# A change to a kernel

A Trainium2 kernel in Tile. Each change is traced through the code before it is run; then its result is given, and at the end why.

## The inputs

From the reference program:

~~~python
D_MODEL = 1024
BATCH = 1
SEQ = 512
DEPTH = 2
DN_HEADS = 8
DN_HEAD_DIM = 128
DN_WIDTH = DN_HEADS * DN_HEAD_DIM
DN_CONV = 4
DN_CHUNK = 64
SWA_Q_HEADS = 16
SWA_KV_HEADS = 2
SWA_HEAD_DIM = 64
SWA_GROUP = SWA_Q_HEADS // SWA_KV_HEADS
SWA_WIDTH = SWA_Q_HEADS * SWA_HEAD_DIM
SWA_KV_WIDTH = SWA_KV_HEADS * SWA_HEAD_DIM
WINDOW = 128
SWA_BLOCK = 128
ROPE_THETA = 500000.0
ROPE_DIM = SWA_HEAD_DIM // 4
D_FF = 2816
FFN_CONV = 3
EPS = 1e-6
IN_SIZES = (3 * DN_WIDTH, DN_WIDTH, DN_HEADS, DN_HEADS, SWA_WIDTH, SWA_KV_WIDTH, SWA_KV_WIDTH, D_MODEL, D_MODEL)
IN_TOTAL = 4 * DN_WIDTH + 2 * DN_HEADS + SWA_WIDTH + 2 * SWA_KV_WIDTH + 2 * D_MODEL
DEPTH_2 = 1
CHUNK = 64
LEFT_CHUNKS = 8
BAND_CHUNKS = LEFT_CHUNKS + 1
BAND = BAND_CHUNKS * CHUNK
N_HEADS = 8
HEAD_DIM = 64
ATTN_WIDTH = N_HEADS * HEAD_DIM
MAX_REL = 128
N_REL = CHUNK + MAX_REL
ATTN_SCALE = 1.0 / math.sqrt(HEAD_DIM)
NEG_INF = -1e30
SSM_WIDTH = 512
SSM_GROUP = 16
SSM_GROUPS = SSM_WIDTH // SSM_GROUP
def setup_inputs(seed=0):
    out = dict(first_inputs(seed))
    for name, value in second_inputs(seed + 1).items():
        if name != "x":
            out[name + "_2"] = value
    return out
def setup_inputs(seed=0):
    import zlib
    import numpy as np
    out = dict(_drawn_inputs(seed))
    spreads = {}
    factors = {'norm_mix': 4.42,
     'dn_norm': 6.836,
     'swa_q_norm': 8.0,
     'swa_k_norm': 8.0,
     'swa_sinks': 4.686,
     'norm_ffn': 2.903,
     'ffn_conv_b': 4.975,
     'norm_gain_2': 8.0,
     'rel_bias_2': 8.0,
     'ssm_a_re_2': 64.0,
     'ssm_a_im_2': 64.0,
     'ssm_log_dt_2': 64.0,
     'ssm_b_re_2': 64.0,
     'ssm_b_im_2': 64.0,
     'ssm_c_re_2': 64.0,
     'ssm_c_im_2': 64.0,
     'b_glu_2': 60.488,
     'gate_bias_2': 45.395,
     'final_gain_2': 7.925}
    for name, (base, spread) in spreads.items():
        noise = np.random.default_rng([zlib.crc32(name.encode()), seed]).standard_normal(out[name].shape)
        drawn = base * np.exp(spread * noise) if base else spread * noise
        out[name] = __import__('jax').numpy.asarray(drawn.astype(out[name].dtype))
    for name, factor in factors.items():
        out[name] = (out[name] * factor).astype(out[name].dtype)
    return out
~~~

## The kernel

This version passes the check below. Parts that the changes do not touch are left out, as marked.

~~~python
from contextlib import ExitStack, contextmanager
import numpy as np
import concourse.bass as bass
import concourse.tile as tile
from concourse import mybir
F32 = mybir.dt.float32
F32R = mybir.dt.float32r
I32 = mybir.dt.int32
AF = mybir.ActivationFunctionType
ALU = mybir.AluOpType
AX = mybir.AxisListType
ADD, SUB, MUL, MAX, MIN = ALU.add, ALU.subtract, ALU.mult, ALU.max, ALU.min
D = 1024
T = 512
DEPTH = 2
NH = 8
# ... lines 17 to 28 stand in the diff
PI2_B = 0.0019350051879882812
PI2_C = 3.019916050561733e-07
RND = 12582912.0
# ... lines 32 to 35 left out
W_GB, W_BG, W_D, W_AR, W_AI, W_DT, W_NG, W_N = 0, 16, 24, 28, 44, 60, 76, 84
V_CONV, V_DNN, V_FC, V_FCB = 0, 96, 97, 97 + 66
V_ADA = V_FCB + 22
# ... lines 39 to 49 stand in the diff
        self.p_raw = pool("raw", 3)
        self.p_hi = pool("whi", 3)
        self.p_lo = pool("wlo", 3)
        self.p_h = pool("h", 2)
        self.p_b4 = pool("b4", 8)
        self.p_qk = pool("qk", 4)
        self.p_t2 = pool("t2", 5)
        self.p_t1 = pool("t1", 3)
        self.p_ts = pool("ts", 2)
        self.p_row = pool("row", 1)
        self.dram = pool("dram", 1, space=bass.MemoryType.DRAM)
        self.mod = [self.dram.tile([1, D], F32, name="mod%d" % i, tag="mod%d" % i, bufs=1) for i in range(2 * DEPTH)]
# ... lines 62 to 69 stand in the diff
    @contextmanager
    def on(self, lane):
        old, self.lane = self.lane, lane
        yield
        self.lane = old
    def b4(self, name, shape=(128, 1024), dt=F32, lane=None):
        lane = lane or self.lane
        return self.p_b4.tile(list(shape), dt, name=name, tag=lane + "4", bufs={"f": 8, "x": 6}[lane])
    def t2(self, name, shape=(128, 512), dt=F32):
        return self.p_t2.tile(list(shape), dt, name=name, tag=self.lane + "2", bufs={"f": 5, "x": 2}[self.lane])
    def t1(self, name, shape=(128, 256), dt=F32):
        return self.p_t1.tile(list(shape), dt, name=name, tag="t1")
    def ts(self, name, n, dt=F32, bufs=None):
        size, bufs = next(c for c in {"f": ((8, 18), (16, 14), (32, 9), (96, 2)), "x": ((8, 18),)}[self.lane] if n <= c[0])
        t = self.p_ts.tile([128, size], dt, name=name, tag=self.lane + "c%d" % size, bufs=bufs)
        return t if n == size else t[:, 0:n]
    def S(self, name, shape=(128, 512), dt=F32):
        return self.pss.tile(list(shape), dt, name=name, tag=self.lane + "s")
    def Gp(self, name, shape=(128, 512)):
        return self.psg.tile(list(shape), F32, name=name, tag="g")
    def tt(self, out, a, b, op, eng=None):
        return (eng or self.V).tensor_tensor(out=out, in0=a, in1=b, op=op)
    def stt(self, out, a, s, b, op0, op1):
        return self.V.scalar_tensor_tensor(out=out, in0=a, scalar=s, in1=b, op0=op0, op1=op1)
    def tsc(self, out, a, s1, op0, s2=None, op1=None):
        if op1 is None:
            return self.V.tensor_scalar(out=out, in0=a, scalar1=s1, scalar2=None, op0=op0)
        return self.V.tensor_scalar(out=out, in0=a, scalar1=s1, scalar2=s2, op0=op0, op1=op1)
    def act(self, out, a, f, **kw):
        return self.A.activation(out, a, f, **kw)
    def mm(self, out, l, r, start=True, stop=True):
        return self.PE.matmul(out, l, r, start=start, stop=stop)
    def tr(self, out, a):
        return self.PE.transpose(out, a, self.ident if a.dtype == F32 else self.ident_r)
    def dump(self, name, ap):
        if name in self.dbg:
            d = self.dbg[name]
            self.SP.dma_start(out=d, in_=ap)
    def setup(self):
# ... lines 109 to 111 left out
        self.SP.dma_start(out=c[:, 0:128], in_=io["cst"][:, 0:128])
# ... lines 113 to 119 left out
        self.V.tensor_copy(self.ones_r, one.broadcast_to([128, 128]))
# ... lines 121 to 124 left out
        self.A.dma_start(out=cc, in_=io["ccol"])
# ... lines 126 to 130 left out
        self.vec = self.const.tile([128, DEPTH, V_N], F32, name="vec")
        self.A.dma_start(out=self.vec, in_=io["vec"])
    def setup_rest(self):
        io = self.io
        self.SP.dma_start(out=self.cst[:, 128:], in_=io["cst"][:, 128:])
        self.ident_r = self.const.tile([128, 128], F32R, name="ident_r")
        self.V.tensor_copy(self.ident_r, self.ident)
        self.tri_r = self.const.tile([128, 128], F32R, name="tri_r")
        self.V.tensor_copy(self.tri_r, self.tri)
        self.mprev_i = self.const.tile([128, 128], I32, name="mprev_i")
        self.SP.dma_start(out=self.mprev_i, in_=io["csti"])
        self.neg = self.const.tile([128, 1], F32, name="neg")
        self.V.memset(self.neg, -1e30)
        self.rows = self.const.tile([128, DEPTH, R_N], F32, name="rows")
        self.SP.dma_start(out=self.rows, in_=io["rowp"].partition_broadcast(128))
        pos = self.const.tile([128, 4], I32, name="pos")
        self.SP.dma_start(out=pos, in_=io["pos"])
        posf = self.const.tile([128, 4], F32, name="posf")
        self.V.tensor_copy(posf, pos)
# ... lines 150 to 169 left out
    def rsqrt(self, out, x, n, scale, eps, name, on_pool=False):
# ... lines 171 to 178 left out
        for _ in range(3):
# ... lines 180 to 183 left out
    def split(self, raw, n, eng=None):
        hi = self.p_hi.tile([128, 1024], F32R, name="whi", tag="whi")
        lo = self.p_lo.tile([128, 1024], F32R, name="wlo", tag="wlo")
        self.act(hi[:, :n], raw[:, :n], AF.Copy)
        self.tt(lo[:, :n], raw[:, :n], hi[:, :n].bitcast(F32), SUB, eng)
        return hi, lo
    def chunk(self, parts, kk, n, eng=None):
# ... lines 191 to 193 left out
        for w in parts:
            c = w.shape[1]
            self.SP.dma_start(out=v[:, :, o:o + c], in_=w.rearrange("(k p) c -> p k c", p=128))
            o += c
        hi, lo = self.split(raw, kk * n, eng)
        self.step()
        return self.views(hi, lo, kk, n)
    @staticmethod
    def views(hi, lo, kk, n):
        f = lambda t: t[:, :kk * n].rearrange("p (k c) -> p k c", k=kk)
        return f(hi), f(lo)
    def gemm_f(self, w, c0, act, consume, ntile=2, parts=None, split=False):
        kt = len(act)
        for g in range(ntile // 2):
            ps = [self.Gp("gf") for _ in range(2)]
            c = c0 + g * 256
            cols = [(c, 256)] if parts is None else [(p, 128) for p in parts]
            m = 2 if (w.tensor.name, c, 0) in self.pre else 4
            groups = [(k0, min(m, kt - k0)) for k0 in range(0, kt, m)]
            def load(k0, n):
                if (w.tensor.name, c, k0) in self.pre:
                    return self.pre.pop((w.tensor.name, c, k0))
                return self.chunk([w[k0 * 128:(k0 + n) * 128, p:p + m] for p, m in cols], n, 256)
            def mms(k0, n, hi, lo, ts):
                for ct in range(2):
                    o = slice(ct * 128, ct * 128 + 128)
                    for k in range(n):
                        ah, al = act[k0 + k]
# ... lines 222 to 228 stand in the diff
                    for a in ch:
                        mms(*a, ts)
            else:
# ... lines 232 to 235 left out
    def gemm_t(self, parts, act, consume, step=2, last=2):
        kt = len(act)
        n = sum(p.shape[1] for p in parts)
        ps = [self.Gp("gt") for _ in range(4)]
        groups = [(k0, min(step, kt - k0)) for k0 in range(0, kt, step)]
        def mms(t, k0, m, hi, lo):
            o = slice(t * 128, t * 128 + 128)
            for k in range(m):
                ah, al = act[k0 + k]
# ... lines 245 to 251 stand in the diff
            if i >= len(groups) - last:
                held.append((k0, m, hi, lo))
                continue
            for t in range(4):
                mms(t, k0, m, hi, lo)
# ... lines 257 to 260 left out
    def later(self, gen, rate=1):
        self.bg.append([gen, rate])
    def step(self):
# ... lines 264 to 267 left out
        if q:
            for _ in range(q[0][1]):
                try:
                    self.whole = next(q[0][0]) == "whole"
                except StopIteration:
                    q.pop(0)
                    break
    def drain(self):
# ... lines 276 to 301 stand in the diff
        for k in range(8):
            raw = self.p_raw.tile([128, 1024], F32, name="raw", tag="raw")
            self.SP.dma_start(out=raw, in_=self.io["w_ada"][l, k * 128:k * 128 + 128, o])
            if k:
                self.stt(acc, raw, self.cc[:, k:k + 1], acc, MUL, ADD)
            else:
                self.tsc(acc, raw, self.cc[:, 0:1], MUL)
            yield
        return acc
    def ada_col(self, l, part, acc, q):
        ps = self.S("ada", (128, 4, 128))
        for f in range(4):
            self.tr(ps[:, f], acc[:, (4 * q + f) * 128:(4 * q + f + 1) * 128])
        d = self.modc[:, l, part // 3, part % 3, 4 * q:4 * q + 4]
        self.V.tensor_reduce(out=d, in_=ps, op=ADD, axis=AX.X)
        c = V_ADA + 8 * part + 4 * q
        self.tt(d, d, self.vec[:, l, c:c + 4], ADD)
        if part % 3 == 1:
            c = V_NORM + 8 * (part // 3) + 4 * q
            self.stt(d, d, 1.0, self.vec[:, l, c:c + 4], ADD, MUL)
    def mod_cols(self, l, parts):
        for p in parts:
            acc = yield from self.ada_acc(l, p)
            for q in range(2):
                self.ada_col(l, p, acc, q)
            yield
    def mod_gate(self, l, part):
        acc = yield from self.ada_acc(l, part)
        hi, lo = self.split(acc, D)
        r, b = acc[0:1], acc[64:65]
        self.G.dma_start(out=b, in_=self.io["b_ada"][l:l + 1, part * D:part * D + D])
        for h in range(2):
            ps = self.S("ada")
            o = slice(h * 512, h * 512 + 512)
            self.mm(ps[0:1], self.ones_r[:, 0:1], hi[:, o], start=True, stop=False)
# ... lines 337 to 340 left out
        self.G.dma_start(out=self.mod[2 * l + part // 3], in_=r)
# ... lines 342 to 344 left out
        self.G.dma_start(out=a, in_=src.partition_broadcast(128))
# ... lines 346 to 354 left out
        self.G.tensor_scalar(out=s, in0=ss[:, 0:1], scalar1=ss[:, 1:2], scalar2=EPS, op0=ADD, op1=ADD)
        self.tt(s, s, self.mhalf[:, 0:1], ALU.pow, self.G)
        return s
    def norm_half(self, xn, t, q, a, b, h):
        ps = self.S("ntr", (128, 4, 128))
# ... lines 360 to 362 left out
        for f in range(4):
            c = slice(4 * q + f, 4 * q + f + 1)
            if f % 2:
                self.act(v[:, f], ps[:, f], AF.Identity, scale=a[:, c], bias=0.0 if b is None else b[:, c])
            elif b is None:
# ... lines 368 to 371 left out
        hi, lo = h[0][:, q * 4:q * 4 + 4, o], h[1][:, q * 4:q * 4 + 4, o]
        self.act(hi, v, AF.Copy)
        self.tt(lo, v, hi.bitcast(F32), SUB)
# ... lines 375 to 380 left out
    def first_norm(self, x0):
# ... lines 382 to 385 left out
        for t in range(4):
            m = self.b4("xm", lane="f")
            self.act(m, xs[t], AF.Square, accum_out=ss[:, t:t + 1])
# ... lines 389 to 391 left out
        def apply(q, acc):
            f2 = slice(2 * q, 2 * q + 2)
            with self.on("x"):
                ps = self.S("ada", (128, 2, 2))
            for part in range(2):
# ... lines 397 to 404 stand in the diff
                ps = self.S("ntr", (128, 2, 2, 128))
                v = self.t2("xn", (128, 2, 2, 128))
                for f in range(2):
                    for i in range(2):
                        self.tr(ps[:, f, i], xs[t + i][:, (2 * q + f) * 128:(2 * q + f) * 128 + 128])
                for f in range(2):
                    a, b = (self.modc[:, 0, 0, i, 2 * q + f:2 * q + f + 1] for i in (1, 0))
                    if f or q < 3:
                        self.act(v[:, f], ps[:, f], AF.Identity, scale=a, bias=b)
# ... lines 414 to 416 left out
                hi, lo = (x[:, f2, o].rearrange("p f (t c) -> p f t c", t=2) for x in h)
                self.act(hi, v, AF.Copy)
                self.tt(lo, v, hi.bitcast(F32), SUB)
        last = None
        for q in range(4):
            acc = self.t2("acc", (128, 2, 256))
            for k2 in range(4):
                raw = self.b4("wa", (128, 2, 2, 256), lane="x")
                for j in range(2):
                    k = 2 * k2 + j
                    self.SP.dma_start(out=raw[:, j], in_=self.io["w_ada"][0, k * 128:k * 128 + 128, 0:2 * D]
                                      .rearrange("p (a c) -> p a c", a=2)[:, :, q * 256:q * 256 + 256])
                    if k:
                        self.stt(acc, raw[:, j], self.cc[:, k:k + 1], acc, MUL, ADD)
                    else:
                        self.tsc(acc, raw[:, j], self.cc[:, 0:1], MUL)
                    if q and k == 2:
                        apply(q - 1, last)
            for c in (1024, 0):
                self.pre[w.tensor.name, c, 2 * q] = self.chunk([w[q * 256:q * 256 + 256, c:c + 256]], 2, 256, self.G)
            last = acc
        apply(3, last)
# ... lines 439 to 442 left out
    def conv(self, l, ps, ti, out):
        w = lambda j: self.vec[:, l, V_CONV + ti * 4 + j:V_CONV + ti * 4 + j + 1]
        acc = self.t2("cacc")
        self.act(acc, ps, AF.Copy, scale=w(3))
        for j in (2, 1, 0):
            s = 3 - j
            self.stt(acc[:, s:], ps[:, 0:T - s], w(j), acc[:, s:], MUL, ADD)
        th = self.t2("cth")
        self.act(th, acc, AF.Tanh, scale=0.5)
        self.stt(out, th, 1.0, acc, ADD, MUL)
    def dn_scalars(self, l, hact):
# ... lines 454 to 464 left out
        self.SP.dma_start(out=self.kvd, in_=kv.rearrange("p a h t d -> p a (h t d)"))
# ... lines 466 to 470 left out
        self.V.reciprocal(z, z)
# ... lines 472 to 483 left out
        ps = self.S("gsc", (128, 3, 32))
# ... lines 485 to 494 left out
        self.dn = dict(g=[v(a.bitcast(F32)) for a in g2], beta=v(bt), egc=v(e[:, 0:32]), edec=v(e[:, 32:64]), egl=v(e[:, 64:96]), neg=v(ne))
        self.dump("dn_g", x)
        self.dump("dn_e", e)
    def decays(self, b):
        dn, hs = self.dn, slice(2 * b, 2 * b + 2)
        rg = [self.b4("rg", (128, 8, 128), F32R) for _ in range(2)]
# ... lines 501 to 511 left out
    def delta_front(self, l, b, hact):
# ... lines 513 to 516 left out
        qk = [self.p_qk.tile([128, 2, T], F32, name="qk", tag="qk") for _ in range(2)]
# ... lines 518 to 521 left out
        def take(which):
            def f(h, ps):
                self.conv(l, ps, (8, 0)[which] + 2 * b + h, qk[h][:, which])
                tp = self.S("qktr", (128, 4, 128))
                for c in range(4):
                    self.tr(tp[:, c], qk[h][:, which, c * 128:c * 128 + 128])
                for c in range(4):
                    self.act(junk, tp[:, c], AF.Square, accum_out=s4[:, which, h, c:c + 1])
                if which == 0:
                    kr = self.t2("kraw", (128, 4, 128))
                    self.act(kr, tp, AF.Copy)
                    kps.append(kr)
# ... lines 534 to 572 left out
    def delta_z(self, l, b, hact):
        w = self.io["w_in"][l]
        sz = []
        def take_z(h, ps):
# ... lines 577 to 580 left out
            sz.append(z)
        self.gemm_f(w, 3072 + 256 * b, hact, take_z)
        return sz
# ... lines 584 to 591 stand in the diff
        for c in range(4):
            o = slice(c * 128, c * 128 + 128)
            kq = None
# ... lines 595 to 619 left out
            if c < 3:
                ns = self.p_t1.tile([128, 2, 128], F32, name="st", tag="st", bufs=2)
                for h in range(2):
                    if c:
                        self.stt(ns[:, h], st[:, h], dn["egl"][:, 2 * b + h, c:c + 1], os[:, 1, h], MUL, ADD)
                    else:
                        self.V.tensor_copy(ns[:, h], os[:, 1, h])
# ... lines 627 to 636 left out
        for h in range(2):
            for c in range(4):
                u = 4 * h + c
                self.act(junk, ot[:, h, c], AF.Square, accum_out=os_[:, u:u + 1])
# ... lines 641 to 643 left out
        self.rsqrt(orr, s2, 8, 1.0 / 128, EPS, "on")
        self.tt(orr, orr, sig, MUL)
        v3 = lambda a: a.rearrange("p (h t) -> p h t", h=2)
# ... lines 647 to 654 stand in the diff
                self.tr(tp[:, c], ot[:, h, c])
            of = self.t2("of")
            self.stt(of, tp.rearrange("p a b -> p (a b)"), self.vec[:, l, V_DNN:V_DNN + 1], sz[h], MUL, MUL)
            self.G.dma_start(out=odn[:, 2 * b + h], in_=of)
            yield
    def substitute(self, ua):
        s1 = lambda n, shape: self.p_t1.tile(list(shape), F32, name=n, tag="s1", bufs=5)
        nd = self.dram.tile([8, 8, 16, 16], F32, name="nd", tag="nd", bufs=2)
        for b in range(8):
            o = slice(b * 16, b * 16 + 16)
            self.SP.dma_start(out=nd[:, b].rearrange("u j i -> j u i"), in_=ua[o, :, 0, o])
        pn = s1("pn", (64, 16, 16))
        self.SP.dma_start(out=pn, in_=nd.rearrange("u b j i -> (u b) j i"))
# ... lines 668 to 671 left out
        for i in range(1, 16):
            tmp = s1("xt", (64, 16, 16))[:, :i, :i]
            self.tt(tmp, x.rearrange("p j c -> p c j")[:, :i, :i], pn[:, :i, i].unsqueeze(1).broadcast_to([64, i, i]), MUL)
            self.V.tensor_reduce(out=x[:, i, 0:i], in_=tmp, op=ADD, axis=AX.X)
        xd = self.dram.tile([8, 8, 16, 16], F32, name="xd", tag="xd", bufs=2)
        self.SP.dma_start(out=xd.rearrange("u b i c -> (u b) i c"), in_=x)
        xq = s1("xq", (128, 8, 16))
        self.SP.dma_start(out=xq, in_=xd.rearrange("u b i c -> (b i) u c"))
        return xq
    def inverse(self, ua, xq):
# ... lines 682 to 697 left out
        for o in halves:
            self.V.transpose(out=v2(wf[:, o]), in_=v2(xf[:, o]))
        ps = self.S("yps", (128, 8, 32))
# ... lines 701 to 708 left out
        ps = self.S("zps", (128, 8, 32))
# ... lines 710 to 718 left out
        for o in halves:
            self.V.transpose(out=v2(wf[:, o]), in_=v2(xf[:, o]))
# ... lines 721 to 760 left out
    def norm_rope(self, x, a, n, t0, wrow, scale, eng=None):
# ... lines 762 to 765 left out
        self.V.tensor_reduce(out=ss.rearrange("p (a n) -> p a n", a=a), in_=sq, op=ADD, axis=AX.X)
# ... lines 767 to 776 left out
        for i, (u, v) in enumerate(((x1, cs), (x2, sn), (x2, cs), (x1, sn))):
            self.tt(tmp[:, i], u, v, MUL, eng)
        self.tt(x1, tmp[:, 0], tmp[:, 1], SUB, eng)
        self.tt(x2, tmp[:, 2], tmp[:, 3], ADD, eng)
# ... lines 781 to 783 left out
        self.G.dma_start(out=k.rearrange("p t h d -> p (t h d)"), in_=self.kvd[:, 0, n])
        v = self.p_t1.tile([128, 4, 64], F32, name="swv", tag="st", bufs=2)
        self.G.dma_start(out=v.rearrange("p t d -> p (t d)"), in_=self.kvd[:, 1, n])
# ... lines 787 to 804 left out
    def swa_front(self, l, g, hact):
        q = [self.b4("swq", (128, 2, 8, 64)) for _ in range(2)]
# ... lines 807 to 813 left out
    def swa_chain(self, l, g, q2, osd):
# ... lines 815 to 832 left out
        for t in range(4):
            p = self.b4("pp", (128, 8, 128))
            mx, nm, den = self.ts("smx", 8), self.ts("snm", 8), self.ts("sden", 8)
            k0 = max(t - 1, 0)
            for i in range(4):
# ... lines 838 to 844 left out
                self.V.copy_predicated(cur, self.mprev_i.unsqueeze(1).broadcast_to([128, 2, 128]), prev)
                h = slice(2 * i, 2 * i + 2)
                self.V.tensor_reduce(out=mx[:, h], in_=cur, op=MAX, axis=AX.X)
                self.stt(nm[:, h], mx[:, h], -1.0, nsink[:, h], MUL, MIN)
                for j in range(2):
                    n = 2 * i + j
                    self.act(p[:, n], cur[:, j], AF.Exp, bias=nm[:, n:n + 1], accum_out=den[:, n:n + 1])
# ... lines 852 to 854 left out
            es = self.ts("ses", 8)
            self.tt(es, sink, nm, ADD)
            self.act(es, es, AF.Exp)
            self.tt(den, den, es, ADD)
            self.V.reciprocal(den, den)
# ... lines 860 to 867 stand in the diff
                tp = self.S("ptr", (128, 4, 128))
                for j in range(4):
                    self.tr(tp[:, j], p[:, 4 * i + j])
# ... lines 871 to 875 left out
            ops = self.S("pvo", (128, 4, 128))
            for i, pt in enumerate((pc, pv) if t else (pc,)):
                for e in range(2):
                    self.mm(ops[64 * e:64 * e + 64], sv[:, t - i], pt[:, e::2, :], start=i == 0, stop=i == min(t, 1))
            ot = self.t2("osw", (128, 4, 128))
            self.act(ot, ops, AF.Copy)
            self.G.dma_start(out=osd[:, 4 * g:4 * g + 4, t * 128:t * 128 + 128], in_=ot)
            yield
    def mixing(self, l, xin, xout, hact):
# ... lines 885 to 891 left out
        def run_out(i):
            while i not in ch:
                yield
            yield from self.delta_out(l, i, ch[i], zs[i], odn)
        for op in SEQ.split():
# ... lines 897 to 899 left out
            elif k == "C":
                self.chain(run_chain(i))
            elif k == "Z":
                zs[i] = self.delta_z(l, i, hact)
            elif k == "O":
                self.chain(run_out(i), True)
            elif k == "Q":
# ... lines 907 to 914 left out
        def reload(src, lanes):
            act = []
            for i in range(4):
                hi, lo = (self.b4(n, (128, 2, T), F32R, lanes[i]) for n in ("rhi", "rlo"))
                r = self.p_raw.tile([128, 1024], F32, name="raw", tag="raw")
                r = r.rearrange("p (j t) -> p j t", j=2)
                self.SP.dma_start(out=r, in_=src[:, 2 * i:2 * i + 2])
                self.act(hi, r, AF.Copy)
                self.tt(lo, r, hi.bitcast(F32), SUB)
                act += [(hi[:, j], lo[:, j]) for j in range(2)]
            return act
        mb = [self.p_qk.tile([128, 2, T], F32, name="mb", tag="qk") for _ in range(4)]
# ... lines 927 to 930 left out
        mv = [self.p_qk.tile([128, 4, T], F32, name="mv", tag="ua", bufs=2) for _ in range(2)]
# ... lines 932 to 952 left out
    def load_x(self, xin, lane, eng=None):
# ... lines 954 to 959 left out
    def add(self, w, act, xs, g=None, done=None):
        ss = [self.ts("nss", 2) for _ in range(4)]
        for c in range(2):
            o = slice(c * 512, c * 512 + 512)
            def f(t, ps):
                m = self.p_t2.tile([128, 512], F32, name="xm", tag="sz", bufs=3)
                x = xs[t][:, o]
                if g is not None:
                    self.tt(m, ps, g[:, o], MUL)
                    self.tt(x, x, m, ADD)
                else:
                    self.stt(x, ps, 0.25, x, MUL, ADD)
                if done:
                    self.act(m, x, AF.Square, scale=D ** -0.5, accum_out=ss[t][:, c:c + 1])
                    if c and t:
                        done(t - 1, ss[t - 1])
            self.gemm_t([w[:, o]], act, f, last=2 + c)
        if done:
            done(3, ss[3])
    def residual(self, w, act, xs, xout, g, a, b):
        h = self.new_h()
        def done(t, ss):
# ... lines 982 to 985 left out
    def ffn(self, l, hact, xin, xout):
# ... lines 987 to 998 left out
        def up(k, n):
            s, gs = [], []
            def fa(j, ps):
                i = k + j
                wc = lambda m: self.vec[:, l, V_FC + 3 * i + m:V_FC + 3 * i + m + 1]
                acc = self.t2("facc")
# ... lines 1005 to 1049 left out
        self.SP.dma_start(out=w, in_=self.io["vec2"])
# ... lines 1051 to 1195 left out
    def ssm(self, us, yd):
# ... lines 1197 to 1201 left out
        def table(q, i, n=2):
            t = self.p_qk.tile([128, 2, 4, 128], F32, name="stb", tag="qk")
            self.SP.dma_start(out=t[:, 0:n].rearrange("p i a b -> p i (a b)"), in_=self.park[q][:, i:i + n])
            return t
        def states(q):
            u = self.p_t2.tile([128, 4, 128], F32, name="su", tag="sz", bufs=3)
            self.SP.dma_start(out=u, in_=ud[q * 128:q * 128 + 128].rearrange("(a p) (r m) -> (p r) a m", p=32, r=4))
# ... lines 1209 to 1211 left out
            for i in range(2):
# ... lines 1213 to 1215 left out
                bu.append(ps)
            d0 = self.t2("sd0", (128, 4, 128))
            self.V.tensor_copy(d0, self.mag4[:, 4 * q:4 * q + 4].unsqueeze(2).broadcast_to([128, 4, 128]))
            self.G.memset(d0[:, :, 0:1], 0.0)
            a2, b2, h2 = (self.b4(n, (128, 2, 4, 128)) for n in ("sa", "sb", "sh"))
            for i in range(2):
# ... lines 1222 to 1225 left out
                self.V.tensor_tensor_scan(out=f(b), data0=f(d0), data1=f(a), initial=0.0, op0=MUL, op1=ADD)
# ... lines 1227 to 1241 left out
            self.act(y, yp, AF.Copy)
            self.G.dma_start(out=yd[q * 128:q * 128 + 128].rearrange("(a p) (s m) -> (p s) a m", p=32, s=4), in_=y)
        st = {}
# ... lines 1245 to 1256 stand in the diff
        kT = [self.b4("bk", (128, 2, T), F32R) for _ in range(2)]
        def take(i, ps):
            for e in range(2):
# ... lines 1260 to 1272 left out
    def band_chain(self, j, qT, kT, v, sz, out):
        io = self.io
        rel = self.b4("rel", (128, 2, 512))
        self.SP.dma_start(out=rel, in_=io["relb"][:, 2 * j:2 * j + 2])
        self.G.memset(rel[0:64, :, 448:512], -1e30)
        with self.on("f"):
            ops = self.S("bo", (128, 4, 128))
        for t in range(4):
# ... lines 1281 to 1283 left out
            for e in range(2):
# ... lines 1285 to 1291 left out
                self.V.tensor_reduce(out=mx, in_=p[:, :n], op=MAX, axis=AX.X)
                self.tsc(mx, mx, -1.0, MUL)
                self.act(p[:, :n], p[:, :n], AF.Exp, bias=mx, accum_out=den)
                self.V.reciprocal(den, den)
                self.tsc(p[:, :n], p[:, :n], den, MUL)
# ... lines 1297 to 1304 stand in the diff
                    self.tr(tp[:, k], p[:, k * 128:k * 128 + 128])
                pt = self.p_t2.tile([128, 4, 128], F32, name="bpt", tag="sz", bufs=3)
                self.act(pt[:, :nk], tp[:, :nk], AF.Copy)
                pts.append(pt)
                yield
            for k in range(nk):
                for e in range(2):
                    h = 2 * j + e
                    self.mm(ops[64 * e:64 * e + 64, t], v[k // 2][:, k % 2, h * 64:h * 64 + 64], pts[e][:, k], start=k == 0, stop=k == t)
            yield
        g = self.t2("bg")
        self.tt(g, ops.rearrange("p a b -> p (a b)"), sz, MUL)
        self.pair(g, out, j % 2)
    def second(self, hact, xin, out):
        io = self.io
        w = io["w_in_2"][0]
        us = [self.b4("us", (128, 2, T)) for _ in range(2)]
# ... lines 1322 to 1325 left out
        v = [self.b4("bv", (128, 2, 512)) for _ in range(2)]
        self.gemm_t([w[:, 1024:1536]], hact, lambda t, ps: self.act(v[t // 2][:, t % 2], ps, AF.Copy))
        def silus(c0, store):
            def f(j, ps):
                th = self.t2("zth")
                self.act(th, ps, AF.Tanh, scale=0.5)
                self.stt(store[:, j], th, 1.0, ps, ADD, MUL)
            self.gemm_f(w, c0, hact, f, ntile=4)
        def gate(part, i, th):
            def f(j, ps):
                k = 8 * part + 2 * i + j
                self.act(th[:, j], ps, AF.Tanh, scale=0.5, bias=self.gbh[:, k:k + 1])
# ... lines 1338 to 1342 left out
        ao = [[self.b4("bao", (128, 2, T), F32R, "x") for _ in range(2)] for _ in range(2)]
        for j in range(4):
# ... lines 1345 to 1348 left out
            for i in ((), (0, 1), (2, 3), ())[j]:
                ms.append(self.p_qk.tile([128, 2, T], F32, name="ms", tag="qk"))
                gate(0, i, ms[i])
        mt = [self.b4("mt", (128, 2, T)) for _ in range(4)]
# ... lines 1353 to 1355 left out
        gy = [[self.b4("gy", (128, 2, T), F32R) for _ in range(2)] for _ in range(2)]
        for j in range(4):
            y = self.t2("ssy")
            self.SP.dma_start(out=y, in_=yd[j * 128:j * 128 + 128])
# ... lines 1360 to 1368 left out
        go = [[self.b4("go", (128, 2, T), F32R, "x") for _ in range(2)] for _ in range(2)]
        gact = self.four(gy)
        for i in range(2):
            ga = []
            def fa(j, ps):
# ... lines 1374 to 1376 left out
                ga.append(a)
            def fb(j, ps):
                k = 4 + 2 * i + j
                th = self.t2("gth")
                self.act(th, ps, AF.Tanh, scale=0.5, bias=self.gbh[:, W_BG + k:W_BG + k + 1])
# ... lines 1382 to 1398 left out
        def done(t, ss):
            rs = self.norm_scale(ss)
            for q in range(2):
# ... lines 1402 to 1404 left out
                self.SP.dma_start(out=out[t][:, o], in_=y)
        self.add(io["w_out_2"][0], self.acts(mh), xs, None, done)
# ... lines 1407 to 1428 left out
def layout(i):
# ... lines 1430 to 1432 left out
    vec = []
    for l in range(DEPTH):
        cv = np.asarray(i["dn_conv"][l]).reshape(4, 24, 128).transpose(2, 1, 0).reshape(128, 96)
        fc = np.asarray(i["ffn_conv"][l]).reshape(3, NFF, 128).transpose(2, 1, 0).reshape(128, 3 * NFF)
        vec.append(np.concatenate([cv, cols(i["dn_norm"][l]), fc, cols(i["ffn_conv_b"][l]),
                                   cols(i["b_ada"][l]), cols(i["norm_mix"][l]), cols(i["norm_ffn"][l])], 1))
    o["vec"] = np.ascontiguousarray(np.stack(vec, 1))
# ... lines 1440 to 1455 left out
def build(ctx, tc, io, out):
# ... lines 1457 to 1461 left out
    xd = [[n.dram.tile([128, D], F32, name="x%d_%d" % (s, t), tag="x%d_%d" % (s, t), bufs=1) for t in range(4)] for s in range(4)]
    for l in range(DEPTH):
# ... lines 1464 to 1469 stand in the diff
    import concourse.bacc as bacc
    from concourse.bass_utils import run_bass_kernel_spmd
# ... lines 1472 to 1476 left out
    for name, a in arrays.items():
        feed[f"in_{name}_dram"] = a
        io[name] = nc.dram_tensor(f"in_{name}_dram", a.shape, mybir.dt.from_np(a.dtype), kind="ExternalInput").ap()
    out = nc.dram_tensor("out_0_dram", (1, T, D), F32, kind="ExternalOutput").ap()
# ... lines 1481 to 1485 left out
~~~

## The check

Each version is built for the chip and then run in the instruction-level simulator with its race detector on. The run must end, and the outputs must be finite and agree with the reference within bounds. A version can fail by a data race, a semaphore race, a deadlock, NaN or inf, wrong values, a read of memory that it has not written, or a refusal by the build. The simulator fills memory that was never written with NaN and refuses most reads of bytes that still belong to an earlier tile. Tile gives a tile its slot at its first write; tiles of one tag take their slots in the order in which the code first writes them, while other ready work may be reordered; a deadlock over slots is found when the kernel is built.

## Change 1, to the kernel above

~~~diff
--- before.py
+++ after.py
@@ -17,12 +17,6 @@
 FF = 2816
 NFF = FF // 128
 EPS = 1e-6
-PACE = 4
-GAP = 6
-OGAP = 8
-WGAP = 1
-SGAP = 7
-BGAP = 3
 SEQ = "F0 C0 F1 Z0 O0 C1 F2 Z1 O1 C2 Q0 Z2 O2 W0 F3 C3 Q1 Z3 O3 W1"
 PI2 = 6.283185307179586
 PI2_A = 6.28125
@@ -39,11 +33,259 @@
 V_NORM = V_ADA + 48
 V_N = V_NORM + 16
 R_QN, R_KN, R_SINK, R_ALOG, R_DTB, R_N = 0, 64, 128, 144, 152, 160
+PE_HZ, GAP_R, GAP_F = 2.39, 13.0, 4.0
+DVE_E, ACT_E, POOL_E, SP_E, PE_E = "DVE", "ACT", "POOL", "SP", "PE"
+class Op:
+    __slots__ = ("n", "eng", "name", "call", "dur", "tail", "dep", "succ", "left", "ready", "tiles", "need", "prio", "start", "mode", "bytes")
+class Eng:
+    def __init__(self, rec, key, eng):
+        self._rec, self._key, self._eng = rec, key, eng
+    def __getattr__(self, name):
+        f = getattr(self._eng, name)
+        return lambda *a, **k: self._rec.add(self._key, name, f, a, k)
+def free_of(ap):
+    n = 1
+    for s, c in ap.ap[1:]:
+        n *= c
+    return n
+class Recorder:
+    def __init__(self, tc):
+        self.tc, self.ops, self.acc, self.tile_of, self.bias = tc, [], {}, {}, 0
+        self.ap_type = None
+    def engine(self, key, eng):
+        return Eng(self, key, eng)
+    def region(self, ap):
+        t = ap.tensor
+        name = t.name
+        space = str(ap.space)
+        if bass.MemoryType.PSUM in space:
+            return name, t, (0, 1, 0, 1)
+        dims = list(ap.ap)
+        off = ap.offset
+        if "SB" in space:
+            pitch = dims[0][0]
+            p0, f0 = off // pitch, off % pitch
+            hi = f0 + sum(s * (c - 1) for s, c in dims[1:]) + 1
+            return name, t, (p0, p0 + dims[0][1], f0, hi)
+        pitch = 1
+        for c in list(t.shape)[1:]:
+            pitch *= c
+        span = sum(s * (c - 1) for s, c in dims if s % pitch == 0) // pitch
+        inner = sum(s * (c - 1) for s, c in dims if s % pitch)
+        p0, f0 = off // pitch, off % pitch
+        if f0 + inner < pitch:
+            return name, t, (p0, p0 + span + 1, f0, f0 + inner + 1)
+        return name, t, (p0, p0 + span + 1 + (f0 + inner) // pitch, 0, pitch)
+    def cost(self, key, name, out, ins, k):
+        if name == "dma_start":
+            n = max(free_of(out) * out.ap[0][1], 1) * 4
+            return (700 if key == POOL_E else 60), n
+        if key == PE_E:
+            r, l = ins[1], ins[0]
+            n = free_of(r)
+            if name == "transpose":
+                return 109 if l.dtype == F32 else 84, 0
+            if r.dtype == F32R:
+                return n / PE_HZ + GAP_R, 0
+            m = free_of(l)
+            if m <= 32:
+                return max(4 * n / PE_HZ / 4, 14), 0
+            if m <= 64:
+                return max(2 * n / PE_HZ, 107) + 2 * GAP_F, 0
+            return max(4 * n / PE_HZ, 212) + 2 * GAP_F, 0
+        n = max([free_of(out)] + [free_of(a) for a in ins])
+        psum = bass.MemoryType.PSUM in str(out.space) or any(bass.MemoryType.PSUM in str(a.space) for a in ins)
+        if key == ACT_E:
+            return 175 + 0.87 * n + (200 if k.get("accum_out") is not None else 0), 0
+        if key == POOL_E:
+            if name == "memset":
+                return 150 + 0.8 * n, 0
+            if name in ("tensor_scalar", "tensor_copy"):
+                return 300 + 3.0 * n, 0
+            return 330 + 2.1 * n, 0
+        if name in ("tensor_tensor", "scalar_tensor_tensor", "copy_predicated", "tensor_reduce", "transpose", "select"):
+            return 110 + 1.16 * n, 0
+        if name == "tensor_tensor_scan":
+            return 150 + 2.8 * n, 0
+        if name == "reciprocal":
+            return 120 + 1.16 * n, 0
+        return (130 + 1.1 * n if psum else 130 + 0.62 * n), 0
+    def add(self, key, name, f, a, k):
+        o = Op()
+        out = k.get("out", a[0] if a else None)
+        outs = [x for x in (out, k.get("accum_out")) if x is not None]
+        ins = [x for x in list(a[0 if "out" in k else 1:]) + [v for n, v in k.items() if n not in ("out", "accum_out")] if hasattr(x, "tensor")]
+        o.n, o.eng, o.name, o.call = len(self.ops), key, name, (f, a, k)
+        o.dur, o.bytes = self.cost(key, name, out, ins, k)
+        o.tail = 170 if key == PE_E else 60
+        o.mode = None
+        if key == PE_E:
+            size = lambda m: 32 if m <= 32 else 64 if m <= 64 else 128
+            o.mode = size(free_of(ins[0])), size(ins[0].ap[0][1])
+        o.dep, o.succ, o.tiles = {}, [], []
+        o.prio = o.n + self.bias
+        if name == "copy_predicated":
+            ins.append(out)
+        for write, aps in ((False, ins), (True, outs)):
+            for ap in aps:
+                nm, t, r = self.region(ap)
+                sp = str(ap.space)
+                on = bass.MemoryType.PSUM in sp or "SB" in sp
+                if not on and getattr(t, "kind", "") == "ExternalInput":
+                    continue
+                if on and not any(x is t for x in o.tiles):
+                    if nm not in self.tile_of:
+                        self.tile_of[nm] = t
+                    t = self.tile_of[nm]
+                    if not any(x.name == nm for x in o.tiles):
+                        o.tiles.append(t)
+                es = self.acc.setdefault(nm, [])
+                keep = []
+                for e in es:
+                    p, w, (a0, a1, b0, b1) = e
+                    hit = a0 < r[1] and r[0] < a1 and b0 < r[3] and r[2] < b1
+                    if hit and (w or write) and p is not o:
+                        o.dep[p.n] = p
+                    if not (write and hit and p is not o and r[0] <= a0 and a1 <= r[1] and r[2] <= b0 and b1 <= r[3]):
+                        keep.append(e)
+                keep.append((o, write, r))
+                self.acc[nm] = keep
+        self.ops.append(o)
+        return o
+    def plan(self):
+        import heapq
+        ops = self.ops
+        for o in ops:
+            o.left = len(o.dep)
+            o.ready = 0.0
+            for p in o.dep.values():
+                p.succ.append(o)
+        uses, order, bufs, place = {}, {}, {}, {}
+        for o in ops:
+            o.need = []
+            for t in o.tiles:
+                nm = t.name
+                if nm not in uses:
+                    uses[nm] = 0
+                    tag = t.tag
+                    order.setdefault(tag, []).append(nm)
+                    bufs[tag] = t.bufs or t.tag_meta.bufs
+                    place[nm] = tag, len(order[tag]) - 1
+                uses[nm] += 1
+                o.need.append(place[nm])
+        freed = {g: [0.0] * b for g, b in bufs.items()}
+        turn = {g: 0 for g in bufs}
+        parked, since = {}, {}
+        last_end = {}
+        engines = (PE_E, DVE_E, ACT_E, POOL_E, SP_E)
+        future = {e: [] for e in engines}
+        avail = {e: [] for e in engines}
+        clock = {e: 0.0 for e in engines}
+        dma_free = 0.0
+        mode = (128, 128)
+        count = 0
+        def offer(o):
+            while o.need:
+                tag, k = o.need[-1]
+                if turn[tag] > k:
+                    o.ready = max(o.ready, since[tag, k])
+                    o.need.pop()
+                    continue
+                if turn[tag] != k or not freed[tag]:
+                    parked.setdefault(tag, {}).setdefault(k, []).append(o)
+                    return
+                since[tag, k] = t = heapq.heappop(freed[tag])
+                turn[tag] += 1
+                o.ready = max(o.ready, t)
+                o.need.pop()
+                wake(tag)
+            heapq.heappush(future[o.eng], (o.ready, o.prio, o.n))
+        def wake(tag):
+            q = parked.get(tag)
+            while q and any(k < turn[tag] for k in q):
+                for o in q.pop(min(q)):
+                    offer(o)
+            if q and freed[tag] and turn[tag] in q:
+                for o in q.pop(turn[tag]):
+                    offer(o)
+        for o in ops:
+            if not o.left:
+                offer(o)
+        seq = []
+        import collections
+        while count < len(ops):
+            best = None
+            for e in engines:
+                t = clock[e]
+                if avail[e]:
+                    s = t
+                elif future[e]:
+                    s = max(t, future[e][0][0])
+                else:
+                    continue
+                if best is None or s < best[0]:
+                    best = (s, e)
+            if best is None:
+                raise RuntimeError("no plan: slots %s" % {g: (turn[g], len(order[g]), sorted(parked.get(g, {}))[:3]) for g in turn if parked.get(g)})
+            s, e = best
+            fe, av = future[e], avail[e]
+            while fe and fe[0][0] <= s:
+                r, p, n = heapq.heappop(fe)
+                heapq.heappush(av, (p, n))
+            p, n = heapq.heappop(av)
+            o = ops[n]
+            o.start = s
+            d = o.dur
+            if e == PE_E:
+                if o.mode != mode:
+                    d += 110
+                    mode = o.mode
+            end = s + d
+            clock[e] = end
+            done = end + o.tail
+            if o.name == "dma_start":
+                dma_free = max(dma_free, end) + o.bytes / 230.0
+                done = max(dma_free, end) + (2300 if e == SP_E else 2600)
+            count += 1
+            seq.append(o)
+            for t in o.tiles:
+                nm = t.name
+                uses[nm] -= 1
+                last_end[nm] = max(last_end.get(nm, 0.0), done)
+                if not uses[nm]:
+                    heapq.heappush(freed[t.tag], last_end[nm])
+                    wake(t.tag)
+            for q in o.succ:
+                q.left -= 1
+                lat = 0.0 if q.eng == e == PE_E else 0.0 if q.eng == e and o.name != "dma_start" else 0.0
+                when = end if (q.eng == e and o.name != "dma_start") else done
+                q.ready = max(q.ready, when)
+                if not q.left:
+                    offer(q)
+        self.end = max(clock.values())
+        return seq
+    def emit(self, seq):
+        info = mybir.DependencyInfo(mybir.DependencyClass.NoSync, mybir.DependencyReason.DATA)
+        last, seen = {}, set()
+        for o in seq:
+            f, a, k = o.call
+            i = f(*a, **k).ins
+            after = [o.eng]
+            for t in o.tiles:
+                if t.name not in seen:
+                    seen.add(t.name)
+                    after.append("slots " + t.tag)
+            for p in dict.fromkeys(last[g] for g in after if g in last):
+                self.tc.add_manual_dep(i, p, info, reason="plan")
+            for g in after:
+                last[g] = i.name
 class Net:
     def __init__(self, ctx, tc, io, dbg=None):
         self.tc, self.nc, self.io, self.dbg = tc, tc.nc, io, dbg or {}
         nc = tc.nc
-        self.V, self.A, self.G, self.PE, self.SP = nc.vector, nc.scalar, nc.gpsimd, nc.tensor, nc.sync
+        rec = self.rec = Recorder(tc)
+        self.V, self.A, self.G = rec.engine(DVE_E, nc.vector), rec.engine(ACT_E, nc.scalar), rec.engine(POOL_E, nc.gpsimd)
+        self.PE, self.SP = rec.engine(PE_E, nc.tensor), rec.engine(SP_E, nc.sync)
         def pool(name, bufs, **kw):
             return ctx.enter_context(tc.tile_pool(name=name, bufs=bufs, **kw))
         self.const = pool("const", 1)
@@ -62,8 +304,6 @@
         self.modc = self.const.tile([128, DEPTH, 2, 2, 8], F32, name="modc")
         self.bg, self.bg2, self.open2, self.whole = [], [], False, True
         self.hold, self.pre = 0, {}
-        self.sides = []
-        self.chains, self.credit, self.pace = [], 0, PACE
         self.psg = pool("psg", 4, space=bass.MemoryType.PSUM)
         self.pss = pool("pss", 2, space=bass.MemoryType.PSUM)
         self.lane = "f"
@@ -222,7 +462,6 @@
                         self.mm(ps[ct][:, ts], hi[:, k, o], ah[:, ts], start=k0 + k == 0, stop=False)
                         self.mm(ps[ct][:, ts], hi[:, k, o], al[:, ts], start=False, stop=False)
                         self.mm(ps[ct][:, ts], lo[:, k, o], ah[:, ts], start=False, stop=k0 + k == kt - 1)
-                        self.tick(3)
             if split and m == 4:
                 ch = [(k0, n, *load(k0, n)) for k0, n in groups]
                 for ts in (slice(0, 256), slice(256, 512)):
@@ -245,7 +484,6 @@
                 self.mm(ps[t][:, :n], ah[:, o], hi[:, k], start=k0 + k == 0, stop=False)
                 self.mm(ps[t][:, :n], ah[:, o], lo[:, k], start=False, stop=False)
                 self.mm(ps[t][:, :n], al[:, o], hi[:, k], start=False, stop=k0 + k == kt - 1)
-                self.tick(3)
         held = []
         for i, (k0, m) in enumerate(groups):
             hi, lo = self.chunk([p[k0 * 128:(k0 + m) * 128, :] for p in parts], m, n)
@@ -276,26 +514,11 @@
         while self.bg:
             self.step()
     def chain(self, gen, side=False):
-        (self.sides if side else self.chains).append(gen)
-    def advance(self, gens, gen):
         with self.on("x"):
-            try:
-                next(gen)
-            except StopIteration:
-                gens.remove(gen)
-    def stage(self):
-        if self.chains:
-            self.advance(self.chains, self.chains[0])
-        for g in list(self.sides):
-            self.advance(self.sides, g)
-    def tick(self, n):
-        self.credit += n
-        while self.credit >= self.pace:
-            self.credit -= self.pace
-            self.stage()
+            for _ in gen:
+                pass
     def flush(self):
-        while self.chains or self.sides:
-            self.stage()
+        pass
     def ada_acc(self, l, part):
         acc = self.p_row.tile([128, 1024], F32, name="acc", tag="acc", bufs=1)
         o = slice(part * D, part * D + D)
@@ -397,8 +620,7 @@
                 for f in range(2):
                     self.mm(ps[:, part, f:f + 1], acc[:, part, f * 128:f * 128 + 128], self.ones[:, 0:1])
             d = self.modc[:, 0, 0, :, f2]
-            self.tc.keep_in_program_order(
-                self.tt(d, ps, self.vec[:, 0, V_ADA:V_ADA + 16].rearrange("p (a k) -> p a k", a=2)[:, :, f2], ADD))
+            self.tt(d, ps, self.vec[:, 0, V_ADA:V_ADA + 16].rearrange("p (a k) -> p a k", a=2)[:, :, f2], ADD)
             d = d[:, 1]
             self.stt(d, d, 1.0, self.vec[:, 0, V_NORM + 2 * q:V_NORM + 2 * q + 2], ADD, MUL)
             for t in (0, 2):
@@ -584,8 +806,6 @@
     def delta_chain(self, l, b, qk, ua, kd, vk, sig):
         dn = self.dn
         xq = self.substitute(ua)
-        for _ in range(GAP):
-            yield
         tt_ = yield from self.inverse(ua, xq)
         ot = self.b4("ot", (128, 2, 4, 128))
         st = None
@@ -647,8 +867,6 @@
         self.tt(ot, ot, v3(orr).unsqueeze(3).broadcast_to([128, 2, 4, 128]), MUL, self.G)
         return ot
     def delta_out(self, l, b, ot, sz, odn):
-        for _ in range(OGAP):
-            yield
         for h in range(2):
             tp = self.S("otr", (128, 4, 128))
             for c in range(4):
@@ -860,8 +1078,6 @@
             for i, e in enumerate((self.V, self.G)):
                 h = slice(4 * i, 4 * i + 4)
                 self.tt(p[:, h], p[:, h], den[:, h].unsqueeze(2).broadcast_to([128, 4, 128]), MUL, e)
-            for _ in range(WGAP):
-                yield
             pc = self.b4("pc", (128, 8, 128))
             pv = self.b4("pv", (128, 8, 128)) if t else None
             for i in range(2):
@@ -1245,12 +1461,9 @@
         for n in range(5):
             if n < 4:
                 st[n] = states(n)
-                for _ in range(SGAP):
-                    yield
             if n:
                 outputs(n - 1, *st.pop(n - 1))
-                for _ in range(SGAP):
-                    yield
+            yield
     def band_front(self, j, hact):
         w = self.io["w_in_2"][0]
         qT = self.b4("bq", (128, 2, T), F32R)
@@ -1297,8 +1510,6 @@
                 ps.append(p)
                 yield
             pts = []
-            for _ in range(BGAP):
-                yield
             for p in ps:
                 tp = self.S("bt", (128, 4, 128))
                 for k in range(nk):
@@ -1464,6 +1675,7 @@
         h = n.mixing(l, x0 if l == 0 else xd[1], xd[2 * l], n.acts(h))
         h = n.ffn(l, n.acts(h), xd[2 * l], xd[2 * l + 1])
     n.second(n.acts(h), xd[3], [out[t * 128:t * 128 + 128] for t in range(4)])
+    n.rec.emit(n.rec.plan())
 _BIG = ["w_ada", "b_ada", "w_in", "w_dn_out", "w_swa_out", "w_o", "w_up", "w_down",
         "w_in_2", "w_glu_2", "w_attn_out_2", "w_ssm_out_2", "w_out_2", "final_gain_2"]
 def kernel(**inputs):
~~~

### Trace

1. Hunks in order.
 - Hunk 1 drops `PACE`, `GAP`, `OGAP`, `WGAP`, `SGAP`, `BGAP`.
 - Hunk 2 adds `Op`, `Eng`, `Recorder`, and makes `self.V/A/G/PE/SP` recording proxies.
 - Hunk 3 removes `sides`, `chains`, `credit`, `pace`.
 - Hunks 4 and 5 remove `tick(3)` from both gemms.
 - Hunk 6 makes `chain` run its generator to the end under lane "x" and empties `flush`.
 - Hunk 7 removes `keep_in_program_order` around one `tt`.
 - Hunks 8 to 12 remove waiting yields, and `ssm` keeps one yield per trip.
 - Hunk 13 calls `n.rec.emit(n.rec.plan())`.
 No tile shape, pool size or operand changes.

2. Does every removed name lose its last user? The printed uses of each constant, of `tick`, `stage` and `advance` go in the same diff. `keep_in_program_order` had to go, since `tt` now returns an `Op`. A use in lines left out cannot be checked.

3. Can `chain` spin for ever? `run_out` holds `while i not in ch: yield`, and the new loop `for _ in gen: pass` never lets other code run. `SEQ` is traced: F0 C0 F1 Z0 O0, where C0 runs fully before O0 is called. C1 precedes Z1 O1; C2 precedes Q0 Z2 O2; C3 precedes Q1 Z3 O3. Each O also follows its Z, so `zs[i]` exists. The storing line of `run_chain` is left out; if it stores on completion, as the wait implies, the loop body never executes. `delta_chain`, `delta_out`, `swa_chain`, `band_chain` and `ssm` all retain a yield, so each is still a generator.

4. Are all operands seen by `add`? With `out=` in keywords, `a[0:]` plus the other keywords are inputs. Otherwise `a[0]` is the output and `a[1:]` are inputs. `activation(out, a, f, scale=a, bias=b)` gives inputs a, scale, bias; `accum_out` joins the outputs. `copy_predicated` adds its output as an input. A matmul with `start=False` has an old write on the same PSUM tile, and a write against a write makes a dependency. The operand set is complete for the printed calls.

5. Is the region test ever too narrow? PSUM returns `(0, 1, 0, 1)`, the whole tile, so accumulation groups and interleaved `start` flags on one tile keep program order. For SBUF, a slice such as `acc[64:65]` gives p0 = 64 and range (64, 65). `hi` is the extreme free offset plus one, which is a superset for views strided only in the free dims. Bitcasts here keep four bytes, so offsets agree.

6. DRAM regions need hand numbers. `nd` is [8,8,16,16], pitch 2048. The write `nd[:, b]` has steps 16, 2048, 1: span 7, inner 240 + 15 = 255, f0 = 256b; at b = 0 that is rows 0..8, columns 0..256, and at b = 7 columns 1792..2048. The read `"u b j i -> (u b) j i"` has step 256 count 64: inner 16128 + 240 + 15 = 16383, not below 2048, so rows 0..0+0+1+7 = 8, all columns. All eight writes are hit. For `ud`, taking rows of 512, the merged (p r) step is 128 count 128 and a is 16384 count 4: span 96, inner 16383, rows 0..97+31 = 128. That is exact too. A partition broadcast has step 0 and adds nothing. No missing edge appears in these DRAM regions.

7. Does pruning lose an edge? An entry is dropped only if the new write covers it fully, and that write already depends on it when it hits. Later accessors of those bytes depend on the new write. The order survives transitively.

8. Can `plan` raise "no plan"? Slots go per tag in first-use order. Take the earliest unfinished recorded op: its predecessors are done, and every lower tile of its tag has had its first use. Slots still held then belong to tiles live at that point in recorded order. So the planner fails only if the recorded order itself exceeds `bufs`.

9. Does the recorded order exceed `bufs`? Running a chain at once frees its inputs earlier than interleaving did. Lane "x4" has 6: C1's `ot` stays live over F2 and Z1, whose printed tiles are in lane "f", and goes at O1. "sz" has 3: Z0 makes at most two and O0 consumes them before Z1. "qk" has 4: the four `ms` tiles come from j = 1 and j = 2; the line starting `ssm`, which needs "qk" for `stb`, is left out. Main chains formerly queued behind each other in the same calling order, while the sides advanced beside them. No printed line raises a peak.

10. Could `parked` lose an op? `offer` advances `turn[tag]` and calls `wake`; `wake` releases every k below `turn`, then k equal to `turn` if a slot is free. Freeing the last use pushes to `freed` and calls `wake` again. Ops sharing the tile, parked under the same k, find `turn > k` and continue. Nothing stays stranded.

11. Can the emitted order deadlock in Tile, when the plan grants slots before an op is issued? `freed` is pushed only when the last user enters `seq`, so in `seq` live tiles never exceed `bufs`. `emit` chains each engine, and chains first touches through `"slots " + t.tag`, both pointing backward in `seq`. All true dependencies also point backward. The combined graph has no cycle on chip tiles.

12. DRAM tiles are outside `o.tiles`, and "nd" and "xd" have `bufs=2`. Could the third `nd` write be issued on SP before the first `nd` read? It needs the third `ua`; the carriers of `ua` in `delta_front` are left out, though "ua" shows `bufs=2`. Block 0's read is ready about one DMA latency after its write, while two whole fronts must pass before block 2's write. That order is unlikely.

13. Does `emit` meet the builder? `add_manual_dep(i, p, info, reason=...)` passes an instruction, a name, a NoSync DATA record and a reason. The later instruction comes first, as an edge from it to its predecessor. NoSync across engines only fixes scheduling order; Tile still derives semaphores from traced accesses, so no race follows from it. Uniqueness of `t.name` and the presence of `t.tag`, `t.tag_meta` rest on the builder.

14. Does reordering break a chip rule? PSUM usage is still four "g" plus two each of "fs" and "xs", eight banks, which is what the Trainium skill's PSUM page gives per partition. Engines, operands and dtypes are unchanged. In hunk 7, `modc` write and readers share a region, so the recorded dependency orders them.

15. Weighing: no certain fault is found. The riskiest new access is a reader emitted ahead of its writer after replanning, closed by `if hit and (w or write) and p is not o:` where the regions are conservative. The residual danger is a slot deadlock or a builder attribute mismatch. The forecast is a pass.

Verdict before the run: it passes the check (chance of passing: 70 in 100).

### Result

The version passed the check. It also gave the right result on a Trainium2 chip.

## Why change 1 passed

A near version deadlocked:

~~~text
DeadlockException: Deadlock detected!
Tile wa_150 (needed by I-4072, InstDMACopy from kernel.py::263) is waiting for a slot of tag 'x4' of pool 'b4' (bufs=6); all of that tag's slots are held by sh_3463, sh_3472, sh_3485, sh_3498, wa_141, wa_142.
If the tiles on a line above must be live at the same time, raise bufs= for their tag or give some of them another tag.
  line 1684, in kernel: with tile.TileContext(nc) as tc:
~~~

From that version to this one:

~~~diff
--- before.py
+++ after.py
@@ -161,5 +161,5 @@
             for p in o.dep.values():
                 p.succ.append(o)
-        uses, order, bufs = {}, {}, {}
+        uses, order, bufs, place = {}, {}, {}, {}
         for o in ops:
             o.need = []
@@ -171,9 +171,10 @@
                     order.setdefault(tag, []).append(nm)
                     bufs[tag] = t.bufs or t.tag_meta.bufs
-                    o.need.append((tag, len(order[tag]) - 1))
+                    place[nm] = tag, len(order[tag]) - 1
                 uses[nm] += 1
+                o.need.append(place[nm])
         freed = {g: [0.0] * b for g, b in bufs.items()}
         turn = {g: 0 for g in bufs}
-        parked = {}
+        parked, since = {}, {}
         last_end = {}
         engines = (PE_E, DVE_E, ACT_E, POOL_E, SP_E)
@@ -187,8 +188,12 @@
             while o.need:
                 tag, k = o.need[-1]
+                if turn[tag] > k:
+                    o.ready = max(o.ready, since[tag, k])
+                    o.need.pop()
+                    continue
                 if turn[tag] != k or not freed[tag]:
-                    parked.setdefault(tag, {})[k] = o
+                    parked.setdefault(tag, {}).setdefault(k, []).append(o)
                     return
-                t = heapq.heappop(freed[tag])
+                since[tag, k] = t = heapq.heappop(freed[tag])
                 turn[tag] += 1
                 o.ready = max(o.ready, t)
@@ -198,6 +203,10 @@
         def wake(tag):
             q = parked.get(tag)
+            while q and any(k < turn[tag] for k in q):
+                for o in q.pop(min(q)):
+                    offer(o)
             if q and freed[tag] and turn[tag] in q:
-                offer(q.pop(turn[tag]))
+                for o in q.pop(turn[tag]):
+                    offer(o)
         for o in ops:
             if not o.left:
~~~

The weak place is slot accounting in `plan`. Rule, from the code: an op may enter `seq` only once every tile it touches has a granted slot. `o.need.append(place[nm])` stands outside the first-use `if`, so each toucher carries the need. `since`, the `turn[tag] > k` branch and the lists in `parked` let later touchers share the grant.

The near version appended a need only for the first recorded toucher. Another op on that tile with no data dependency on the first could enter `seq` before any slot was granted. `emit` then made it the tile's first touch and chained the tag's slots in that order.

The message fits. Four `sh` tiles, one per `states(q)` of the late `ssm`, hold x4 slots beside `wa_141` and `wa_142`, while the early `wa_150` waits. The `sh` tiles can be released only after work that depends on the early `wa` loads, so the slots never come free. Which op touched `sh` early stands in left-out lines; likely one that needs no earlier result. The build raised the deadlock, so nothing of that version reached a chip. The kernel before change 1 has no planner or manual chain, so tiles took slots in written order. This version ran correctly on the chip as well.

The trace in hindsight. Steps 10 and 11 decided it: sharers of a tile are parked under one `k`, and live tiles in `seq` stay within `bufs`. Neither quotes `o.need.append(place[nm])`, on which both rest, and step 15 names the dependency test as the riskiest place instead. The DRAM spans of step 6 and the eight banks of step 14 recount correctly. Steps 2, 3, 9 and 12 rest partly on left-out lines, as does the row size of `ud` in step 6; step 13 rests on builder behaviour. The pass settles the doubts about tile attributes and slot deadlock for this build.

To carry over. When a planner reorders recorded ops and fixes tile first touches, check that every op touching a tile, not only the first recorded one, waits for that tile's slot grant.
